# A change to a kernel

A Trainium2 kernel in Tile. Each change is traced through the code before it is run; then its result is given, and at the end why.

## The reference

~~~python
import numpy as np
def setup_inputs():
    m, k, n = 4096, 4096, 4096
    return {
        "a": np.random.randn(m, k).astype(np.float32),
        "b": np.random.randn(k, n).astype(np.float32),
        "bias": np.random.randn(n).astype(np.float32),
    }
def reference(a: np.ndarray, b: np.ndarray, bias: np.ndarray) -> np.ndarray:
    return np.tanh(np.matmul(a, b) + bias)
import numpy as _np_drawn
_drawn = setup_inputs
def setup_inputs():
    _np_drawn.random.seed(43460892)
    return _drawn()
~~~

## The kernel

This version passes the check below.

~~~python
from contextlib import ExitStack
import concourse.bass as bass
import concourse.tile as tile
from concourse import mybir
from concourse._compat import with_exitstack
from concourse.bass import ds
P = 128
QP = 32
NB = 512
NCW = 2 * NB
T = 16
TB = 4
TP = T // 2
PLAIN = 3
WARM = 8
fp32 = mybir.dt.float32
fp16 = mybir.dt.float16
bf16 = mybir.dt.bfloat16
ADD = mybir.AluOpType.add
SUB = mybir.AluOpType.subtract
MUL = mybir.AluOpType.mult
TANH = mybir.ActivationFunctionType.Tanh
COPY = mybir.ActivationFunctionType.Copy
PRODUCTS = {
    0: ("m2", "s2", "b11"),
    2: ("m5", "s5", "b22"),
    4: ("m3", "a11", "d3"),
    5: ("m1", "s1", "d1"),
    6: ("m4", "a22", "d4"),
    8: ("m6", "s6", "e6"),
    10: ("m7", "s7", "e7"),
}
SLOTS = 7
LEAD = 3
FIRST = {0: 6, 2: 0, 4: 4, 5: 5, 6: 2, 8: 8, 10: 10}
LAST = (ds(0, 384), ds(384, 128))
TWICE = {1: ("m3", "m4"), 2: ("m3", "m4"), 3: ("m3", "m4")}
TWO = {"m3": ("a11", "d3", "c", 0), "m4": ("a22", "d4", "d", 1), "m6": ("s6", "e6", "w", None)}
STREAMED = (1, 2, 3)
STREAM = ((1, 1), (0, 0), "d3", "d4", "d1", "e7", "e6")
PLACE = {
    "m3": {"s2": 0, "s5": 1, "s1": 2, "s6": 3, "s7": 0},
    "m4": {"s2": 1, "s5": 2, "s1": 0, "s6": 3, "s7": 1},
    "m6": {"s2": 0, "s5": 2, "s1": 1, "s6": 3, "s7": 2},
}
OVER = {"e6": (0, 1), "e7": (1, 0)}
HALF = (ds(0, NB // 2), ds(NB // 2, NB // 2))
QUADS = ("a11", "a12", "a21", "a22")
ORDER = "ABCCBAABCCBAABCCBAABCCBA"
ROWS = {"A": (0, 1), "B": (2, 3), "C": (4, 5)}
CTILES = (("e7_2", "e6_2"), ("e7_3", "e6_3"))
@with_exitstack
def kernel_body(
    ctx: ExitStack,
    tc: tile.TileContext,
    a: bass.AP,
    b: bass.AP,
    bias: bass.AP,
    out: bass.AP,
):
    nc = tc.nc
    M, K = a.shape
    K2, N = b.shape
    assert (M, K, K2, N) == (4096, 4096, 4096, 4096)
    NC = N // NCW
    NP = M // (2 * P)
    KQ = K // 4
    singles = ctx.enter_context(tc.tile_pool(name="singles", bufs=1))
    bops = ctx.enter_context(tc.tile_pool(name="bops", bufs=1))
    quads = ctx.enter_context(tc.tile_pool(name="quads", bufs=2))
    sums = ctx.enter_context(tc.tile_pool(name="sums", bufs=3))
    wide = ctx.enter_context(tc.tile_pool(name="wide", bufs=8))
    temps = ctx.enter_context(tc.tile_pool(name="temps", bufs=2))
    outs = ctx.enter_context(tc.tile_pool(name="outs", bufs=3))
    psum = ctx.enter_context(tc.tile_pool(name="psum", bufs=1, space=bass.MemoryType.PSUM))
    dram = ctx.enter_context(tc.tile_pool(name="dram", bufs=1, space=bass.MemoryType.DRAM))
    ctx.enter_context(tc.manual_schedule())
    def tt(out_, in0, in1, op):
        nc.vector.tensor_tensor(out=out_, in0=in0, in1=in1, op=op)
    zeros = singles.tile([P, NB], fp16, name="zeros")
    ident = singles.tile([P, P], fp16, name="ident")
    scratch = [dram.tile([P, 4, T, P], fp16, name=f"scratch_{i}") for i in range(NP)]
    def bank(n, s, what):
        two = items[n][2] is not None
        if what == "w":
            return banks[5 + 2 * (n % 2)]
        if what == "z":
            return banks[4 + 2 * (n % 2) + (s if two else 0)]
        return banks[(0 if what == "d" else 2) + (s if two else n % 2)]
    items = []
    for c in range(NC):
        order = list(range(NP)) if c % 2 == 0 else list(range(NP - 1, -1, -1))
        duo = tuple(order[:2])
        if c > 0:
            items += [(c, duo, 0, True), (c, duo, 1, True)]
        items += [(c, (i,), None, False) for i in order[2 if c else PLAIN:-2]]
        duo = tuple(reversed(order[-2:]))
        if c < NC - 1:
            items += [(c, duo, 0, False), (c, duo, 1, False)]
        else:
            items += [(c, (i,), None, False) for i in order[-2:]]
    early = {*range(5, NP)}
    partner, twos, streams = {}, {}, {}
    for c in TWICE:
        alone = [
            n for n, item in enumerate(items)
            if item[0] == c and item[2] is None and (c > 1 or item[1][0] in early)
        ]
        alone = alone[: len(alone) // 2 * 2]
        partner.update(zip(alone[::2], alone[1::2]))
        twos.update({n: [i for i in TWICE[c] if i == "m3" or n > alone[1]] for n in alone})
        if c in STREAMED:
            streams[c] = alone[2 : -2 if c == NC - 1 else None : 2]
            for n in streams[c]:
                twos[n].append("m6")
                twos[n + 1].append("m6")
    second = {v: k for k, v in partner.items()}
    def by_two(n, what):
        return what in twos.get(n, ())
    def alters(n):
        return by_two(n, "m6") and items[n + 2][2] is not None
    def again(n):
        return items[n][3]
    def stays(n):
        return n + 2 < len(items) and items[n + 2][3]
    def natural(n):
        c, pairs, part, _ = items[n]
        return not again(n) and (c == 0 or (c == 1 and pairs[0] not in early))
    def kept(n):
        c, pairs, part, _ = items[n]
        return natural(n) and (c == 1 or pairs[0] in early)
    nat, aset = {}, {}
    def load_nat(n, r):
        c, pairs, part, _ = items[n]
        for u in range(2):
            if n < LEAD:
                tl = wide.tile([P, 4, KQ // 2], fp16, name="nat", tag="wide")
                for q in (0, 2, 1, 3):
                    src = a[ds((2 * pairs[0] + r) * P, P), ds(q * KQ + u * KQ // 2, KQ // 2)]
                    nc.gpsimd.dma_start(
                        out=tl[ds(q * QP, QP), :, :],
                        in_=src.rearrange("(mb p) k -> p mb k", p=QP),
                    )
            elif part is None:
                tl = wide.tile([P, 2, KQ], fp16, name="nat", tag="wide")
                for q in (0, 2, 1, 3):
                    src = a[ds((2 * pairs[0] + r) * P + u * 2 * QP, 2 * QP), ds(q * KQ, KQ)]
                    nc.gpsimd.dma_start(
                        out=tl[ds(q * QP, QP), :, :],
                        in_=src.rearrange("(mb p) k -> p mb k", p=QP),
                    )
            else:
                tl = wide.tile([P, 4, KQ // 2], fp16, name="nat", tag="wide")
                for q in (0, 2, 1, 3):
                    src = a[ds((2 * pairs[u] + r) * P, P), ds(q * KQ + part * KQ // 2, KQ // 2)]
                    nc.gpsimd.dma_start(
                        out=tl[ds(q * QP, QP), :, :],
                        in_=src.rearrange("(mb p) k -> p mb k", p=QP),
                    )
            nat[n, r, u] = tl
    def quad(n, name):
        if name not in aset[n]:
            aset[n][name] = quads.tile([P, T, P], fp16, name=name, tag=name)
        return aset[n][name]
    def transpose(dst, src, lowest):
        nb, tb = src.shape[2], src.shape[3] // QP
        split = [(0, nb, "P mb b (t x) -> P mb b t x")]
        if lowest:
            split = [(0, 1, "P mb b (x t) -> P mb b t x"), (1, nb - 1, split[0][2])]
        for b0, n, order in split:
            if n:
                nc.vector.transpose(
                    dst[:, ds(b0 * tb, n * tb), :].rearrange(
                        "P (b t) (mb p) -> P mb b t p", t=tb, p=QP
                    ),
                    src[:, :, ds(b0, n), :].rearrange(order, t=tb),
                )
    def turn(n, name, u):
        c, pairs, part, _ = items[n]
        r, h = int(name[1]) - 1, int(name[2]) - 1
        src = nat[n, r, u].rearrange("P mb (b h k) -> P mb b h k", h=2, k=TB * QP)[:, :, :, h, :]
        if part is None and n >= LEAD:
            dst = quad(n, name)[:, :, ds(u * 2 * QP, 2 * QP)]
        else:
            dst = quad(n, name)[:, ds(u * TP, TP), :]
        transpose(dst, src, h == 0 and not part and not (u and n < LEAD))
    def stored(n, name):
        c, pairs, part, _ = items[n]
        i = QUADS.index(name)
        if part is None:
            return [(quad(n, name), scratch[pairs[0]][:, i, :, :])]
        return [
            (quad(n, name)[:, ds(s * TP, TP), :], scratch[p][:, i, ds(part * TP, TP), :])
            for s, p in enumerate(pairs)
        ]
    def keep(n, name):
        if kept(n):
            for here, there in stored(n, name):
                nc.sync.dma_start(out=there, in_=here)
    def fetch(n, name):
        for here, there in stored(n, name):
            nc.sync.dma_start(out=here, in_=there)
    def by_four(x):
        return x if len(x.shape) == 4 else x.rearrange("p (a b) m -> p a b m", b=TB)
    def asum(n, name, half=None):
        s = aset[n]
        x, y = {
            "s2": ("a21", "a22"), "s5": ("a12", "a11"), "s1": ("a22", "a11"),
            "s6": ("a21", "a11"), "s7": ("a22", "a12"),
        }[name]
        over = {"s6": "a21", "s7": "a12"}.get(name)
        if half == 1:
            pass
        elif name == "s6" and n in partner and by_two(n, "m6"):
            s[name] = side[:, :, ds(NB, NB)].rearrange("p a (b m) -> p a b m", m=P)
            tt(s[name], by_four(s[x]), by_four(s[y]), SUB)
            return
        elif over is None or stays(n):
            s[name] = sums.tile([P, T, P], fp16, name=name, tag="sum")
        else:
            s[name] = s[over]
        ts_ = ds(0, T) if half is None else ds(half * TP, TP)
        tt(s[name][:, ts_], s[x][:, ts_], s[y][:, ts_], SUB)
    bop, raw = {}, {}
    side = bops.tile([P, TB, NCW], fp16, name="side", tag="side")
    def new_bop(name, blk):
        if blk == 0 and name in ("b11", "e6"):
            bop[name, blk] = side[:, :, ds(0 if name == "b11" else NB, NB)]
        else:
            bop[name, blk] = bops.tile([P, TB, NB], fp16, name=f"{name}_{blk}", tag=f"{name}_{blk}")
        return bop[name, blk]
    def load_b(dst, c, blk, h, j, nt=TB):
        off = b.offset + (2 * blk + h) * TB * QP * N + c * NCW + j * NB
        dx, dt = (1, QP) if h or blk else (TB, 1)
        for t in range(0, TB, nt):
            for q in (0, 2, 1, 3):
                src = bass.AP(
                    tensor=b.tensor, offset=off + (q * KQ + t * dt) * N,
                    ap=[[dx * N, QP], [dt * N, nt], [1, NB]],
                )
                nc.gpsimd.dma_start(out=dst[ds(q * QP, QP), ds(t, nt)], in_=src)
    def load_raw(name, c, blk):
        raw[name, blk] = wide.tile([P, TB, NB], fp16, name=name, tag="wide")
        nt = TB // 2 if c == 2 and name == "b21" else TB
        load_b(raw[name, blk], c, blk, *((0, 1) if name == "b12" else (1, 0)), nt)
    def load_op(name, c, blk):
        load_b(new_bop(name, blk), c, blk, *((0, 0) if name == "b11" else (1, 1)))
    def bsum(name, blk):
        x, y, op = {
            "d3": ("b12", "b22", ADD), "d1": ("b11", "b22", SUB), "d4": ("b11", "b21", ADD),
            "e6": ("b11", "b12", ADD), "e7": ("b21", "b22", ADD),
        }[name]
        x, y = (bop[i, blk] if (i, blk) in bop else raw[i, blk] for i in (x, y))
        tt(new_bop(name, blk), x, y, op)
    bias_bc = singles.tile([P, NCW], fp32, name="bias_bc")
    def load_bias(c):
        nb = NB if c == NC - 1 else NCW
        for n0 in range(0, NCW, nb):
            src = bias[ds(c * NCW + n0, nb)]
            nc.sync.dma_start(
                out=bias_bc[:, ds(n0, nb)],
                in_=bass.AP(tensor=src.tensor, offset=src.offset, ap=[[0, P], *src.ap]),
            )
    def bias_parts():
        x = bops.tile([2 * QP, 2, NB], fp32, name="x", tag="d1_1")
        parts = bops.tile([2 * QP, 3, NB], bf16, name="parts", tag="d4_1")
        pick = bops.tile([2 * QP, 2, P], bf16, name="pick", tag="e6_1")
        nc.vector.memset(zeros, 0.0)
        nc.vector.memset(ident, 1.0)
        nc.vector.memset(x[:, 0], 0.0)
        nc.sync.dma_start(out=x[::QP, 0], in_=bias[:NCW].rearrange("(j n) -> j n", n=NB))
        nc.vector.memset(pick, 0.0)
        for j in range(2):
            nc.vector.memset(pick[ds(j * QP, 1), j], 1.0)
        return x, parts, pick
    def split_bias(i, x, parts, pick):
        if i == 0:
            nc.vector.tensor_scalar(
                out=parts[:, 0], in0=x[:, 0], scalar1=3e38, scalar2=-3e38,
                op0=mybir.AluOpType.min, op1=mybir.AluOpType.max,
            )
            tt(x[:, 1], x[:, 0], parts[:, 0], SUB)
        else:
            nc.vector.tensor_copy(parts[:, 1], x[:, 1])
            tt(parts[:, 2], x[:, 1], parts[:, 1], SUB)
    def spread_bias(x, parts, pick):
        ps = [psum.tile([P, NB], fp32, name="spread", tag=f"ps_{4 + j}") for j in range(2)]
        for i in range(3):
            for j in range(2):
                nc.tensor.matmul(ps[j], pick[:, j], parts[:, i], start=i == 0, stop=i == 2)
        for j in range(2):
            nc.scalar.copy(bias_bc[:, ds(j * NB, NB)], ps[j])
    state, asides = {}, {}
    def last_product(n, left, right):
        c, (pair,), part, _ = items[n]
        st = state[n, 0]
        for to, half, queue in ((st["v"], LAST[0], nc.sync), (st["w"], LAST[1], nc.scalar)):
            for t in range(T):
                nc.tensor.matmul(
                    to[:, half], aset[n][left][:, t, :], bop[right, t // TB][:, t % TB, half],
                    start=False, stop=t == T - 1, skip_group_check=True,
                )
            o = new_out()
            nc.scalar.activation(o[:, half], to[:, half], TANH)
            queue.dma_start(
                out=out[ds((2 * pair + 1) * P, P), ds(c * NCW + NB + half.start, half.size)],
                in_=o[:, half],
            )
    def product(n, what, left, right):
        c, pairs, part, _ = items[n]
        for s, pair in enumerate(pairs):
            st = state.setdefault((n, s), {})
            where = {"m2": "z", "m5": "z", "m1": "z", "m7": "z", "m3": "c", "m4": "d", "m6": "v"}[what]
            if n < LEAD:
                where = {"m1": "w", "m7": "w"}.get(what, where)
            st[where] = bank(n, s, where)
            ts_ = range(T) if part is None else range(TP)
            for i, t in enumerate(ts_):
                at = aset[n][left][:, t + s * TP, :]
                tb = t if part is None else part * TP + t
                bt = bop[right, tb // TB][:, tb % TB, :]
                nc.tensor.matmul(
                    st[where], at, bt,
                    start=(what == "m2" or n < LEAD and what == "m1") and i == 0, stop=i == len(ts_) - 1,
                    skip_group_check=True,
                )
            if n < LEAD:
                lead_after(n, what, st)
            else:
                after(n, s, what, st)
    def store(o, pair, r, c, j):
        nc.sync.dma_start(
            out=out[ds((2 * pair + r) * P, P), ds(c * NCW + j * NB, NB)], in_=o
        )
    def new_out():
        return outs.tile([P, NB], fp32, name="o", tag="o")
    def result(src, *where):
        o = new_out()
        nc.scalar.activation(o, src, TANH)
        store(o, *where)
    def after(n, s, what, st):
        c, pairs, part, _ = items[n]
        pair = pairs[s]
        first, last = part in (None, 0), part in (None, 1)
        if what == "m2":
            add21 = bias_bc[:, :NB] if first else asides[pair][0]
            add12 = bias_bc[:, NB:] if first else asides[pair][1]
            st["d"] = bank(n, s, "d")
            if by_two(n, "m4"):
                st["ds"] = temps.tile([P, NB], fp32, name="ds", tag="ds")
                tt(st["ds"], st["z"], add21, ADD)
            else:
                tt(st["d"], st["z"], add21, ADD)
            st["s"] = temps.tile([P, NB], fp32, name="s", tag="sc")
            tt(st["s"], st["z"], add12, SUB)
        elif what == "m5":
            st["c"] = bank(n, s, "c")
            if by_two(n, "m3"):
                tt(st["s"], st["z"], st["s"], SUB)
                if n in second:
                    twice_after(n, "m3")
            else:
                tt(st["c"], st["z"], st["s"], SUB)
        elif what == "m3":
            if last:
                st["cs"] = temps.tile([P, NB], fp32, name="cs", tag="sc")
                nc.scalar.copy(st["cs"], st["c"])
                if not first:
                    tt(st["cs"], st["cs"], asides[pair][2], ADD)
                result(st["c"], pair, 0, c, 1)
            else:
                asides[pair] = [
                    tl[:, i]
                    for tl in (wide.tile([P, 2, NB], fp32, name="aside", tag="wide") for _ in range(2))
                    for i in range(2)
                ]
                nc.scalar.copy(asides[pair][1], st["c"])
        elif what == "m1":
            if last:
                st["v"] = bank(n, s, "v")
                if n in partner:
                    twice(n, "m3", 2)
                if n < len(items) - 1:
                    tt(st["v"], st["cs"], st["z"], SUB)
                else:
                    st["w"] = bank(n - 1, s, "z")
                    for to, half in ((st["v"], LAST[0]), (st["w"], LAST[1])):
                        tt(to[:, half], st["cs"][:, half], st["z"][:, half], SUB)
            else:
                st["v"] = bank(n, s, "v")
                nc.scalar.activation(st["v"], st["z"], COPY, scale=-1.0)
        elif what == "m4":
            if last:
                st["ds"] = temps.tile([P, NB], fp32, name="ds", tag="ds")
                nc.scalar.copy(st["ds"], st["d"])
                if not first:
                    tt(st["ds"], st["ds"], asides[pair][3], ADD)
                result(st["d"], pair, 1, c, 0)
            else:
                nc.scalar.copy(asides[pair][0], st["d"])
        elif what == "m6":
            if last:
                result(st["v"], pair, 1, c, 1)
            else:
                nc.scalar.copy(asides[pair][2], st["v"])
        else:
            if last:
                if n in twos and n + 2 < len(items) and not again(n + 2) and not natural(n + 2):
                    fetch(n + 2, "a12")
                o = new_out()
                tt(o, st["ds"], st["z"], SUB)
                nc.scalar.activation(o, o, TANH)
                store(o, pair, 0, c, 0)
            else:
                nc.scalar.activation(asides[pair][3], st["z"], COPY, scale=-1.0)
    lefts, rights, away = [], {}, {}
    def new_right(what, *names):
        for name in names:
            rights[what, name] = wide.tile([P, TP, NB // 2], fp16, name="g", tag="wide")
    def new_lefts():
        lefts[:] = [
            tl[:, ds(i * TP, TP)]
            for tl in (wide.tile([P, T, P], fp16, name="h", tag="wide") for _ in range(2))
            for i in range(2)
        ]
    def quarter(what, r, j, i):
        return bop[TWO[what][1], 2 * r + i][:, :, HALF[j]]
    def twice_right(what, name):
        x, y, op = {
            "d1": ((0, 0), (1, 1), SUB), "d4": ((0, 0), (1, 0), ADD), "d3": ((0, 1), (1, 1), ADD),
            "e6": ((0, 0), (0, 1), ADD), "e7": ((1, 0), (1, 1), ADD),
        }[name]
        over = OVER.get(name)
        for i in range(2):
            if (what, name) in rights:
                to = rights[what, name][:, ds(i * TB, TB)]
            else:
                to = quarter(what, *over, i)
            tt(to, quarter(what, *x, i), quarter(what, *y, i), op)
    def move(what, c, out_):
        for name, (r, j) in OVER.items():
            if out_:
                away[what, c, name] = dram.tile([P, TP, NB // 2], fp16, name=f"away_{what}_{c}_{name}")
            for i in range(2):
                there = away[what, c, name][:, ds(i * TB, TB)]
                here = quarter(what, r, j, i)
                nc.sync.dma_start(*(there, here) if out_ else (here, there))
    def twice_left(n, what, name):
        left = TWO[what][0]
        p, q = (
            [by_four(aset[i][left])[:, ds(h * TP // TB, TP // TB)] for h in range(2)]
            for i in (n, partner[n])
        )
        x, y = {
            "s2": (q[0], q[1]), "s5": (p[1], p[0]), "s1": (q[1], p[0]),
            "s6": (q[0], p[0]), "s7": (p[1], q[1]),
        }[name]
        tt(by_four(lefts[PLACE[what][name]]), x, y, SUB)
    def twice_clear(n, what):
        where = TWO[what][2]
        for i, j in ((n, 1), (partner[n], 0)):
            nc.scalar.copy(bank(i, 0, where)[:, HALF[j]], zeros[:, HALF[0]])
    def twice(n, what, group):
        left_, right_, where, wh = TWO[what]
        p, q = bank(n, 0, where), bank(partner[n], 0, where)
        w = q[:, HALF[1]] if wh is None else banks[5 + 2 * (n % 2)][:, HALF[wh]]
        def one(to, left, right):
            over = OVER.get(right, right)
            for t in range(TP):
                if isinstance(left, str):
                    at = lefts[PLACE[what][left]][:, t]
                else:
                    at = by_four(aset[left[0]][left_])[:, left[1] * TP // TB + t // TB, t % TB]
                if (what, right) in rights:
                    bt = rights[what, right][:, t]
                else:
                    bt = quarter(what, *over, t // TB)[:, t % TB]
                nc.tensor.matmul(
                    to, at, bt, start=False, stop=t == TP - 1, skip_group_check=True
                )
            if what == "m6":
                pull()
        if group == 0 and what == "m6":
            one(p[:, HALF[1]], "s5", (1, 1))
            one(q[:, HALF[0]], "s2", (0, 0))
        elif group == 0:
            one(q[:, HALF[0]], "s2", (0, 0))
            one(p[:, HALF[1]], "s5", (1, 1))
        if group == 0:
            x = new_out()[:, HALF[0]]
            nc.scalar.copy(x, q[:, HALF[0]])
            tt(w, x, p[:, HALF[1]], ADD)
        elif group == 5:
            one(p[:, HALF[1]], (n, 0), "d3")
            one(q[:, HALF[0]], (partner[n], 1), "d4")
        elif group == 1:
            one(w, "s1", "d1")
            if what != "m6":
                one(q[:, HALF[0]], (partner[n], 1), "d4")
                one(p[:, HALF[1]], (n, 0), "d3")
            x = new_out()[:, HALF[0]]
            nc.scalar.copy(x, w)
            tt(p[:, HALF[0]], q[:, HALF[0]], x, SUB)
            tt(q[:, HALF[1]], p[:, HALF[1]], x, SUB)
        if group in (2, 3):
            one(p[:, HALF[0]], "s7", "e7")
        if group in (2, 4):
            one(q[:, HALF[1]], "s6", "e6")
        if group in (2, 3):
            twice_after(n, what)
        if group in (2, 4) and what != "m3":
            twice_after(partner[n], what)
    def twice_after(n, what):
        c, (pair,), part, _ = items[n]
        st = state[n, 0]
        if what == "m3":
            st["cs"] = temps.tile([P, NB], fp32, name="cs", tag="sc")
            tt(st["cs"], st["c"], st["s"], ADD)
            result(st["cs"], pair, 0, c, 1)
        elif what == "m6":
            o = new_out()
            nc.scalar.copy(o, st["v"])
            tt(o, o, bank(n, 0, "w"), ADD)
            nc.scalar.activation(o, o, TANH)
            store(o, pair, 1, c, 1)
        else:
            tt(st["ds"], st["ds"], st["d"], ADD)
            result(st["ds"], pair, 1, c, 0)
    forms, blocks, queue, pulled = {}, {}, [], [0]
    def put_form(c, name):
        forms[c, name] = dram.tile([P, TP, NB // 2], fp16, name=f"form_{c}_{STREAM.index(name)}")
        for i in range(2):
            here = ds(i * TB, TB)
            if isinstance(name, tuple):
                nc.gpsimd.dma_start(out=forms[c, name][:, here], in_=quarter("m6", *name, i))
        if not isinstance(name, tuple):
            stage = rights["m6", name] = rights["m4", ("d1", "d4", "d3")[STREAM.index(name) % 3]]
            twice_right("m6", name)
            nc.gpsimd.dma_start(out=forms[c, name], in_=stage)
            del rights["m6", name]
    def put_block(c, blk):
        blocks[c, blk] = dram.tile([P, TB, NB], fp16, name=f"block_{c}_{blk}")
        nc.gpsimd.dma_start(out=blocks[c, blk], in_=bop["e6", blk])
    def begin(c):
        queue.extend((c, name) for n in streams[c] for name in STREAM)
        for i in range(3):
            pull()
    def pull():
        if queue:
            c, name = queue.pop(0)
            pulled[0] += 1
            rights["m6", name] = bops.tile(
                [P, TP, NB // 2], fp16, name="form", tag=f"e6_{1 + pulled[0] % 3}"
            )
            nc.gpsimd.dma_start(out=rights["m6", name], in_=forms[c, name])
    def bring_block(c, blk):
        nc.gpsimd.dma_start(out=new_bop("e6", blk), in_=blocks[c, blk])
    def lead_bias(n):
        nc.scalar.copy(bank(n, 0, "d"), bias_bc[:, :NB])
    def set_aside(st):
        st["zs"] = temps.tile([P, NB], fp32, name="zs", tag="sc")
        nc.scalar.copy(st["zs"], st["z"])
    def lead_add(n):
        c, (pair,), part, _ = items[n]
        st = state[n, 0]
        if n == 0:
            set_aside(st)
        tt(st["d"], st["d"], st["zs"], ADD)
        st["ds"] = temps.tile([P, NB], fp32, name="ds", tag="ds")
        nc.scalar.copy(st["ds"], st["d"])
    def lead_after(n, what, st):
        c, (pair,), part, _ = items[n]
        if what == "m2":
            st["c"] = bank(n, 0, "c")
            tt(st["c"], bias_bc[:, NB:], st["z"], SUB)
            if n:
                set_aside(st)
        elif what == "m3":
            st["cs"] = temps.tile([P, NB], fp32, name="cs", tag="sc")
            nc.scalar.copy(st["cs"], st["c"])
            result(st["d"], pair, 1, c, 0)
        elif what == "m1":
            st["v"] = st["c"]
            tt(st["v"], st["cs"], st["w"], SUB)
        elif what == "m5":
            o = new_out()
            tt(o, st["cs"], st["z"], ADD)
            nc.scalar.activation(o, o, TANH)
            store(o, pair, 0, c, 1)
            tt(st["ds"], st["ds"], st["z"], SUB)
        elif what == "m6":
            result(st["v"], pair, 1, c, 1)
        elif what == "m7":
            o = new_out()
            tt(o, st["ds"], st["w"], SUB)
            nc.scalar.activation(o, o, TANH)
            store(o, pair, 0, c, 0)
    work = {}
    def at_slot(slot, f, *args):
        work.setdefault(slot, []).append((f, args))
    def prepare(n):
        s0 = SLOTS * (n - 1)
        part = items[n][2]
        if again(n):
            at_slot(s0, lambda: aset[n].update((i, aset[n - 2][i]) for i in QUADS))
        elif natural(n):
            loads = {0: (-5, -4), 1: (4, 5), 2: (6, 7)}.get(n, (s0 - 7, s0 - 4))
            for r in (1, 0):
                at_slot(loads[1 - r], load_nat, n, r)
                if n == 1 and r:
                    at_slot(loads[0], store_ends, "A")
            turns = {
                0: (("a22", (-2, -1)), ("a21", (-2, -1)), ("a11", (3, 3)), ("a12", (3, 4))),
                1: (("a22", (5, 6)), ("a21", (5, 6)), ("a11", (8, 9)), ("a12", (8, 9))),
                2: (("a22", (10, 10)), ("a21", (12, 12)), ("a11", (14, 14)), ("a12", (15, 15))),
                3: (("a22", (15, 15)), ("a21", (17, 17)), ("a11", (18, 18)), ("a12", (19, 19))),
            }.get(n, [(i, (s0 + x, s0 + y)) for i, (x, y) in {
                "a22": (0, 0), "a21": (2, 2), "a11": (3, 4), "a12": (5, 5)
            }.items()])
            for name, at in turns:
                at_slot(at[0], turn, n, name, 0)
            for name, at in turns:
                at_slot(at[1], turn, n, name, 1)
                if n == 0 and name == "a22":
                    at_slot(-1, asum, n, "s2", 0)
                if n:
                    at_slot(at[1], keep, n, name)
        else:
            behind = n - 2 in partner
            for name, at in (
                ("a22", 1 if behind and by_two(n - 2, "m4") else 0), ("a21", 1),
                ("a11", -1 if n in second else 0 if behind else 2), ("a12", 4),
            ):
                if name != "a12" or n - 2 not in twos:
                    at_slot(s0 + at, fetch, n, name)
        late = stays(n)
        end_ = n == len(items) - 1
        sums_at = {"s2": 4, "s5": 6, "s1": 9}
        sums_at["s6"] = 12 if late else 13 if end_ else 8
        sums_at["s7"] = 15 if late else 12 if end_ else 13
        if n == 0:
            at_slot(-1, asum, n, "s2", 1)
            sums_at = {"s1": 10, "s5": 11, "s6": 12, "s7": 13}
        elif n == 1:
            sums_at = {"s2": 6, "s1": 9, "s5": 9, "s6": 13, "s7": 15}
        elif n == 2:
            sums_at = {"s2": 6, "s1": 8, "s5": 9, "s6": 12, "s7": 13}
        elif n == 3:
            sums_at["s2"] = 3
        elif n - 2 in partner and by_two(n - 2, "m4"):
            sums_at["s2"] = 3
        if n - 2 in twos and n not in twos and part is None:
            sums_at["s5"] = 8
        if n in second and alters(second[n]):
            sums_at["s7"] = 11
        if by_two(n, "m6"):
            sums_at["s6"] = 10 if n in partner else 5
        for name, at in sums_at.items():
            at_slot(s0 + at, asum, n, name)
        if n < LEAD:
            at_slot(s0 + 11, lead_add, n)
            if n:
                at_slot(s0 + 4, lead_bias, n)
    def change(c, part, n):
        s0 = SLOTS * n
        blks = (2 * part, 2 * part + 1)
        for i, blk in enumerate(blks):
            at_slot(s0 + 1, load_op, "b11", c, blk)
            at_slot(s0 + 3, load_op, "b22", c, blk)
            at_slot(s0 + (4 if part else -3), load_raw, "b12", c, blk)
            at_slot(s0 + (8 if part else -2), load_raw, "b21", c, blk)
            s1 = s0 + 2 * part + i
            at_slot(s1 + 8, bsum, "d3", blk)
            at_slot(s1 + 9, bsum, "e6", blk)
            at_slot(s1 + 11, bsum, "d1", blk)
            at_slot(s1 + 12, bsum, "d4", blk)
            at_slot(s1 + 13, bsum, "e7", blk)
    mb = {}
    def opening_b(i, *js):
        for j in js or (0, 1):
            name = f"b{i % 2 + 1}{j + 1}"
            if i % 2 == j:
                load_op(name, 0, i // 2)
            else:
                load_raw(name, 0, i // 2)
    def right(kt, j):
        i, t = divmod(kt, TB)
        name = f"b{i % 2 + 1}{j + 1}"
        return (bop if i % 2 == j else raw)[name, i // 2][:, t, :]
    def down(m, j, k0, k1, fresh=False, stop=False):
        for kt in range(k0, k1):
            nc.tensor.matmul(
                mb[m % 4, j], aq[m, kt // T][:, kt % T, :], right(kt, j),
                start=fresh and kt == k0, stop=stop and kt == k1 - 1, skip_group_check=True,
            )
    aq = {}
    for h in range(2):
        for m in range(4):
            aq[m, h] = quads.tile([P, T, P], fp16, name=f"o{QUADS[m]}", tag=QUADS[m])
        for m in ROWS["C"]:
            aq[m, h] = bops.tile([P, T, P], fp16, name="ao", tag=CTILES[h][m - 4])
    rest = [(temps, "sc"), (temps, "ds"), (outs, "o"), (temps, "sc"), (temps, "ds"), (outs, "o"), (outs, "o")]
    taken = [0]
    def narrow(name):
        pool, tag = rest[taken[0] % len(rest)]
        taken[0] += 1
        return pool.tile([P, NB], fp32, name=name, tag=tag)
    spill = {}
    def put_aside(m, j):
        spill[m, j] = narrow("spill")
        nc.scalar.copy(spill[m, j], mb[m % 4, j])
    def bring_back(m, j):
        nc.scalar.copy(mb[m % 4, j], spill.pop((m, j)))
    def add_bias(m, aside):
        for j in range(2):
            to = spill[m, j] if aside else mb[m, j]
            tt(to, to, bias_bc[:, ds(j * NB, NB)], ADD)
    landed = {}
    def land(key, m, k0, nk, nrow=2):
        tl = sums.tile([P, 4 * nrow, nk * QP], fp16, name="land", tag="sum")
        for q in (0, 2, 1, 3):
            src = a[ds(m * P, nrow * P), ds(q * KQ + k0 * QP, nk * QP)]
            nc.gpsimd.dma_start(
                out=tl[ds(q * QP, QP)], in_=src.rearrange("(mb p) k -> p mb k", p=QP)
            )
        landed[key] = (tl, m, k0, nk)
    def turn_in(key, rows, k0=None, nk=None):
        tl, m0, l0, ln = landed[key]
        k0, nk = (l0, ln) if k0 is None else (k0, nk)
        for m in rows:
            src = tl[:, ds(4 * (m - m0), 4), ds((k0 - l0) * QP, nk * QP)]
            transpose(
                aq[m, k0 // T][:, ds(k0 % T, nk), :],
                src.rearrange("P mb (b k) -> P mb b k", k=min(nk, TB) * QP), k0 == 0,
            )
    def fill(n, w):
        ps = psum.tile([P, NB], fp32, name="warm", tag="ps_3")
        for i in range(n):
            nc.tensor.matmul(
                ps[:, ds(0, w)], zeros[:, :P], zeros[:, :w], start=i == 0, stop=i == n - 1
            )
    first = sums.tile([P, 4, 4, TB * QP], fp16, name="first", tag="sum")
    coarse = [bops.tile([P, 4, TB * QP], fp32, name="coarse", tag=t) for t in ("d3_1", "d3_2")]
    def load_first(m, queue, out_):
        src = a[ds(m * P, P), :].rearrange("p (q k) -> p q k", q=4)[:, :, ds(0, TB * QP)]
        queue.dma_start(out=out_, in_=src)
    load_first(0, nc.sync, coarse[0])
    load_first(1, nc.scalar, coarse[1])
    bias_tiles = bias_parts()
    fill(WARM, NB)
    load_first(2, nc.gpsimd, first[:, 2])
    nc.gpsimd.affine_select(
        out=ident, in_=ident, compare_op=mybir.AluOpType.is_equal, fill=0.0,
        base=0, pattern=[[-1, P]], channel_multiplier=1,
    )
    load_first(3, nc.gpsimd, first[:, 3])
    new_bop("b11", 0)
    raw["b12", 0] = side[:, :, ds(NB, NB)]
    for t in range(0, TB, 2):
        for q in (0, 2, 1, 3):
            src = bass.AP(
                tensor=b.tensor, offset=b.offset + (q * KQ + t) * N,
                ap=[[TB * N, QP], [N, 2], [1, NCW]],
            )
            nc.gpsimd.dma_start(out=side[ds(q * QP, QP), ds(t, 2), :], in_=src)
    land("C0", 4, 0, TP)
    opening_b(1)
    land("B1", 2, TB, TP)
    def turn_first(m, copy):
        if m < 2:
            copy(first[:, m], coarse[m])
        if m == 0:
            split_bias(0, *bias_tiles)
        tp = psum.tile([P, TB, P], fp16, name="tp", tag=f"ps_{4 + m}")
        for t in range(TB):
            nc.tensor.transpose(tp[:, t, :], first[:, m, :].rearrange("P q (x t) -> P t (q x)", t=TB)[:, t], ident)
        for t in range(0, TB, 2):
            copy(aq[m, 0][:, ds(t, 2), :], tp[:, ds(t, 2), :])
    turn_first(0, nc.vector.tensor_copy)
    fill(1, NB)
    turn_first(1, nc.scalar.copy)
    fill(3, NB)
    split_bias(1, *bias_tiles)
    turn_first(2, nc.vector.tensor_copy)
    fill(1, NB)
    turn_first(3, nc.scalar.copy)
    spread_bias(*bias_tiles)
    fill(2, NB)
    land("A1", 0, TB, TP)
    opening_b(2)
    for m in range(4):
        for j in range(2):
            mb[m, j] = psum.tile([P, NB], fp32, name=f"ps_{2 * m + j}", tag=f"ps_{2 * m + j}")
    banks = [mb[i] for i in ((3, 0), (0, 0), (2, 1), (1, 0), (2, 0), (0, 1), (3, 1), (1, 1))]
    ends = {}
    def end(m, j):
        if m in ROWS["C"]:
            if m not in ends:
                ends[m] = wide.tile([P, 2, NB], fp32, name="ends", tag="wide")
            o = ends[m][:, j]
        else:
            ends[m, j] = o = narrow("o") if m in ROWS["B"] or (m, j) == (0, 1) else new_out()
        nc.scalar.activation(o, mb[m % 4, j], TANH)
    def store_ends(g):
        for j in range(2):
            for m in reversed(ROWS[g]):
                nc.gpsimd.dma_start(
                    out=out[ds(m * P, P), ds(j * NB, NB)],
                    in_=ends[m][:, j] if g == "C" else ends[m, j],
                )
    def visit(v):
        g = ORDER[v]
        i = ORDER[:v].count(g)
        rows = ROWS[g]
        across = [(m, j) for j in range(2) for m in rows]
        if v == 0:
            for m in range(4):
                for j in range(2):
                    down(m, j, 0, 2, True)
        if i == 0 and g in "AB":
            for m, j in across:
                down(m, j, 2, TB, stop=True)
                if g == "A":
                    put_aside(m, j)
            return
        leaves = g != "B" and g != ORDER[v + 1]
        if i == 7:
            across = [(m, j) for j in range(2) for m in reversed(rows)]
        for m, j in across if v > 4 else [(m, j) for m in rows for j in range(2)]:
            down(m, j, TB * i, TB * (i + 1), i == 0, leaves or i == 7)
            if i == 7:
                end(m, j)
                if (m, j) == (3, 0):
                    lead_bias(0)
                if g == "B":
                    bring_back(*next(iter(spill)))
            elif leaves:
                put_aside(m, j)
            other = m + 4 if g == "A" else m - 4
            if leaves and i < 7 and (other, j) in spill:
                bring_back(other, j)
    def last_visit(j):
        for m in ROWS["A"]:
            down(m, j, 7 * TB, 8 * TB, stop=True)
            end(m, j)
    for slot, f, *args in (
        (-22, turn_in, "C0", (4, 5)),
        (-21, add_bias, 2, False), (-21, add_bias, 3, False),
        (-20, add_bias, 0, True), (-20, add_bias, 1, True),
        (-20, land, "C2", 4, TP, TP), (-20, opening_b, 3),
        (-19, turn_in, "B1", (2,), TB, 2), (-19, turn_in, "B1", (2,), TB + 2, 2),
        (-19, turn_in, "B1", (3,), TB, TB),
        (-18, turn_in, "A1", (0,), TB, 2), (-18, turn_in, "A1", (0,), TB + 2, 2),
        (-18, turn_in, "A1", (1,), TB, TB), (-18, turn_in, "A1", (0, 1), TP, TB),
        (-17, turn_in, "B1", (2, 3), TP, TB),
        (-17, land, "B3", 2, 3 * TB, TP), (-17, land, "A3", 0, 3 * TB, TP), (-17, opening_b, 4),
        (-17, add_bias, 4, True), (-17, add_bias, 5, True), (-17, bsum, "d4", 0),
        (-16, turn_in, "C2", (4, 5)),
        (-15, land, "C4", 4, T, TP), (-15, opening_b, 5),
        (-15, bsum, "d3", 0), (-15, bsum, "e6", 0), (-14, bsum, "d1", 0), (-14, bsum, "e7", 0),
        (-13, turn_in, "B3", (2, 3), 3 * TB, TB), (-13, turn_in, "B3", (2, 3), T, TB),
        (-13, turn_in, "A3", (0, 1), 3 * TB, TB), (-13, turn_in, "A3", (0, 1), T, TB),
        (-12, land, "B5", 2, 5 * TB, TP), (-12, land, "A5", 0, 5 * TB, TP), (-12, opening_b, 6),
        (-12, bsum, "d4", 1), (-12, bsum, "d3", 1), (-11, bsum, "e6", 1), (-11, bsum, "d1", 1),
        (-10, turn_in, "C4", (4, 5)), (-10, bsum, "e7", 1),
        (-9, land, "C6", 4, 6 * TB, TP), (-9, opening_b, 7),
        (-9, bsum, "d4", 2), (-8, bsum, "d3", 2), (-8, bsum, "e6", 2),
        (-7, turn_in, "B5", (2, 3)), (-7, turn_in, "A5", (0, 1)),
        (-6, land, "AB7", 0, 7 * TB, TB, 4),
        (-6, bsum, "d1", 2), (-6, bsum, "e7", 2),
        (-4, turn_in, "C6", (4, 5)),
        (-3, bsum, "d4", 3), (-3, bsum, "d3", 3), (-3, bsum, "d1", 3),
        (-2, turn_in, "AB7", (2, 3)),
        (0, turn_in, "AB7", (0, 1)), (0, bsum, "e6", 3), (1, bsum, "e7", 3),
        (0, store_ends, "B"), (7, store_ends, "C"),
    ):
        at_slot(slot, f, *args)
    for n in range(len(items)):
        aset[n] = {}
        prepare(n)
    for c in range(1, NC):
        n = next(n for n in range(len(items)) if items[n][0] == c)
        change(c, 0, n - 2)
        change(c, 1, n - 1)
        at_slot(SLOTS * (n - 1) + 3, load_bias, c)
    for c in TWICE:
        s0 = SLOTS * next(n for n in range(len(items)) if items[n][0] == c)
        at_slot(s0 + 10, rights.clear)
        at_slot(s0 + 10, new_right, "m3", "d1", "d4", "d3")
        for i, name in enumerate(("d1", "d4", "d3", "e6", "e7")):
            at_slot(s0 + 10 + i, twice_right, "m3", name)
        at_slot(s0 + 10, new_right, "m4", "d1")
        at_slot(s0 + 14, new_right, "m4", "d4", "d3")
        later = 0
        if c in STREAMED:
            later = 8
            for at, name in zip((15, 15, 15, 16, 17, 19, 20), STREAM):
                at_slot(s0 + at, put_form, c, name)
            for blk in range(4):
                at_slot(s0 + 21, put_block, c, blk)
                at_slot(SLOTS * streams[c][-1] + 15, bring_block, c, blk)
            at_slot(s0 + 30, begin, c)
        for at, name in ((15 + later, "d1"), (16 + later, "d4"), (17 + later, "d3"), (28, "e6"), (29, "e7")):
            at_slot(s0 + at, twice_right, "m4", name)
        at_slot(s0 + 14, new_lefts)
        if c < NC - 1:
            s1 = SLOTS * max(n for n in partner if items[n][0] == c)
            for what, there, back in (("m3", 6, 13 if c == 1 else 6), ("m4", 10, 14)):
                at_slot(s0 + there, move, what, c, True)
                at_slot(s1 + back, move, what, c, False)
    groups = {}
    for n in partner:
        s0 = SLOTS * n
        for name, at in (("s2", 1), ("s5", 1), ("s1", 2), ("s6", 3), ("s7", 4)):
            at_slot(s0 + at, twice_left, n, "m3", name)
        at_slot(s0 + 2, twice_clear, n, "m3")
        groups.setdefault(s0 + 2, []).append((n, "m3", 0))
        groups.setdefault(s0 + 4, []).append((n, "m3", 1))
        if by_two(n, "m6"):
            for name, at in (("s5", 7), ("s2", 8), ("s1", 10), ("s6", 10), ("s7", 10)):
                at_slot(s0 + at, twice_left, n, "m6", name)
            at_slot(s0 + 8, twice_clear, n, "m6")
            groups[s0 + 9] = [(n, "m6", 0)]
            groups[s0 + 10] = [(n, "m6", 5)]
            groups[s0 + 12] = [(n, "m6", 1)]
            groups[s0 + (13 if alters(n) else 14)] = [(n, "m6", 2)]
        if by_two(n, "m4"):
            for name, at in (("s2", 4), ("s5", 5), ("s1", 6), ("s6", 6), ("s7", 7)):
                at_slot(s0 + at, twice_left, n, "m4", name)
            at_slot(s0 + 5, twice_clear, n, "m4")
            groups[s0 + 6] = [(n, "m4", 0)]
            groups[s0 + 7] = [(n, "m4", 1)]
            if partner[n] == len(items) - 1:
                groups[s0 + 8] = [(n, "m4", 3)]
                groups[s0 + 13] = [(n, "m4", 4)]
            else:
                at = 9 if by_two(n, "m6") else 8
                groups.setdefault(s0 + at, []).append((n, "m4", 2))
    for slot in range(1 - len(ORDER), SLOTS * len(items) + 4):
        for f, args in work.get(slot, ()):
            f(*args)
        if slot < 0:
            visit(slot + len(ORDER) - 1)
        elif slot == 3:
            last_visit(0)
            last_visit(1)
        for pos, p in PRODUCTS.items():
            n, r = divmod(slot - pos, SLOTS)
            if p[0] == "m7" and alters(second.get((slot - 6) // SLOTS)):
                n, r = divmod(slot - 6, SLOTS)
            elif p[0] == "m7" and r == 0 and alters(second.get(n)):
                continue
            if r == 0 and 0 <= n < len(items):
                if n < LEAD:
                    product(n, *PRODUCTS[FIRST[pos]])
                elif p[0] in ("m3", "m4", "m6") and by_two(n, p[0]):
                    pass
                elif n < len(items) - 1 or p[0] not in ("m6", "m7"):
                    product(n, *p)
                elif p[0] == "m6":
                    product(n, *PRODUCTS[10])
                else:
                    last_product(n, *PRODUCTS[8][1:])
        for group in groups.get(slot, ()):
            twice(*group)
_INS = ['a', 'b', 'bias']
_OUTS = [((4096, 4096), 'float32')]
def kernel(**inputs):
    import numpy as _np
    import concourse.bacc as _bacc
    import concourse.tile as _tile
    from concourse import mybir as _mybir
    from concourse.bass_utils import run_bass_kernel_spmd as _run
    nc = _bacc.Bacc("TRN2", target_bir_lowering=False, num_devices=1)
    arrays, args = {}, []
    for name in _INS:
        a = _np.ascontiguousarray(inputs[name])
        if a.dtype.kind in "iu":
            a = a.astype(_np.int64)
        arrays[f"in_{name}_dram"] = a
        args.append(nc.dram_tensor(f"in_{name}_dram", a.shape, _mybir.dt.from_np(a.dtype), kind="ExternalInput").ap())
    for i, (shape, dtype) in enumerate(_OUTS):
        dt = _mybir.dt.from_np(_np.dtype(dtype))
        args.append(nc.dram_tensor(f"out_{i}_dram", shape, dt, kind="ExternalOutput").ap())
    with _tile.TileContext(nc) as tc:
        kernel_body(tc, *args)
    r = _run(nc, [arrays], core_ids=[0])
    got = tuple(r.results[0][f"out_{i}_dram"] for i in range(len(_OUTS)))
    return got[0]
~~~

## The check

Each version is built for the chip and then run in the instruction-level simulator with its race detector on. The run must end, and the outputs must be finite and agree with the reference within bounds. A version can fail by a data race, a semaphore race, a deadlock, NaN or inf, wrong values, a read of memory that it has not written, or a refusal by the build. The simulator fills memory that was never written with NaN and refuses most reads of bytes that still belong to an earlier tile. Tile gives a tile its slot at its first write; tiles of one tag take their slots in the order in which the code first writes them, while other ready work may be reordered; a deadlock over slots is found when the kernel is built.

## Change 1, to the kernel above

~~~diff
--- before.py
+++ after.py
@@ -68,7 +68,8 @@
     singles = ctx.enter_context(tc.tile_pool(name="singles", bufs=1))
     bops = ctx.enter_context(tc.tile_pool(name="bops", bufs=1))
     quads = ctx.enter_context(tc.tile_pool(name="quads", bufs=2))
-    sums = ctx.enter_context(tc.tile_pool(name="sums", bufs=3))
+    sums = ctx.enter_context(tc.tile_pool(name="sums", bufs=2))
+    spare = ctx.enter_context(tc.tile_pool(name="spare", bufs=1))
     wide = ctx.enter_context(tc.tile_pool(name="wide", bufs=8))
     temps = ctx.enter_context(tc.tile_pool(name="temps", bufs=2))
     outs = ctx.enter_context(tc.tile_pool(name="outs", bufs=3))
@@ -110,15 +111,13 @@
         partner.update(zip(alone[::2], alone[1::2]))
         twos.update({n: [i for i in TWICE[c] if i == "m3" or n > alone[1]] for n in alone})
         if c in STREAMED:
-            streams[c] = alone[2 : -2 if c == NC - 1 else None : 2]
+            streams[c] = alone[2:-2:2]
             for n in streams[c]:
                 twos[n].append("m6")
                 twos[n + 1].append("m6")
     second = {v: k for k, v in partner.items()}
     def by_two(n, what):
         return what in twos.get(n, ())
-    def alters(n):
-        return by_two(n, "m6") and items[n + 2][2] is not None
     def again(n):
         return items[n][3]
     def stays(n):
@@ -200,6 +199,13 @@
     def fetch(n, name):
         for here, there in stored(n, name):
             nc.sync.dma_start(out=here, in_=there)
+    turns = [0]
+    def new_sum(shape, dt, name, n=None):
+        pool = sums
+        if not by_two(n, "m6"):
+            turns[0] += 1
+            pool = spare if turns[0] % 3 == 0 else sums
+        return pool.tile(shape, dt, name=name, tag="sum")
     def by_four(x):
         return x if len(x.shape) == 4 else x.rearrange("p (a b) m -> p a b m", b=TB)
     def asum(n, name, half=None):
@@ -216,7 +222,7 @@
             tt(s[name], by_four(s[x]), by_four(s[y]), SUB)
             return
         elif over is None or stays(n):
-            s[name] = sums.tile([P, T, P], fp16, name=name, tag="sum")
+            s[name] = new_sum([P, T, P], fp16, name, n)
         else:
             s[name] = s[over]
         ts_ = ds(0, T) if half is None else ds(half * TP, TP)
@@ -506,9 +512,16 @@
             one(p[:, HALF[0]], "s7", "e7")
         if group in (2, 4):
             one(q[:, HALF[1]], "s6", "e6")
-        if group in (2, 3):
+        if group in (2, 3) and what != "m6":
             twice_after(n, what)
-        if group in (2, 4) and what != "m3":
+        if group in (2, 4) and what == "m4":
+            twice_after(partner[n], what)
+        if group == 6:
+            for i in (n, partner[n]):
+                state[i, 0]["o"] = new_out()
+                nc.scalar.copy(state[i, 0]["o"], state[i, 0]["v"])
+        if group == 7:
+            twice_after(n, what)
             twice_after(partner[n], what)
     def twice_after(n, what):
         c, (pair,), part, _ = items[n]
@@ -518,8 +531,7 @@
             tt(st["cs"], st["c"], st["s"], ADD)
             result(st["cs"], pair, 0, c, 1)
         elif what == "m6":
-            o = new_out()
-            nc.scalar.copy(o, st["v"])
+            o = st["o"]
             tt(o, o, bank(n, 0, "w"), ADD)
             nc.scalar.activation(o, o, TANH)
             store(o, pair, 1, c, 1)
@@ -543,15 +555,15 @@
         nc.gpsimd.dma_start(out=blocks[c, blk], in_=bop["e6", blk])
     def begin(c):
         queue.extend((c, name) for n in streams[c] for name in STREAM)
-        for i in range(3):
+        for i in range(4):
             pull()
     def pull():
         if queue:
             c, name = queue.pop(0)
             pulled[0] += 1
-            rights["m6", name] = bops.tile(
-                [P, TP, NB // 2], fp16, name="form", tag=f"e6_{1 + pulled[0] % 3}"
-            )
+            i = pulled[0] % 4
+            pool, tag = (bops, f"e6_{i}") if i else (spare, "sum")
+            rights["m6", name] = pool.tile([P, TP, NB // 2], fp16, name="form", tag=tag)
             nc.gpsimd.dma_start(out=rights["m6", name], in_=forms[c, name])
     def bring_block(c, blk):
         nc.gpsimd.dma_start(out=new_bop("e6", blk), in_=blocks[c, blk])
@@ -651,8 +663,6 @@
             sums_at["s2"] = 3
         if n - 2 in twos and n not in twos and part is None:
             sums_at["s5"] = 8
-        if n in second and alters(second[n]):
-            sums_at["s7"] = 11
         if by_two(n, "m6"):
             sums_at["s6"] = 10 if n in partner else 5
         for name, at in sums_at.items():
@@ -717,7 +727,7 @@
             tt(to, to, bias_bc[:, ds(j * NB, NB)], ADD)
     landed = {}
     def land(key, m, k0, nk, nrow=2):
-        tl = sums.tile([P, 4 * nrow, nk * QP], fp16, name="land", tag="sum")
+        tl = new_sum([P, 4 * nrow, nk * QP], fp16, "land")
         for q in (0, 2, 1, 3):
             src = a[ds(m * P, nrow * P), ds(q * KQ + k0 * QP, nk * QP)]
             nc.gpsimd.dma_start(
@@ -739,7 +749,7 @@
             nc.tensor.matmul(
                 ps[:, ds(0, w)], zeros[:, :P], zeros[:, :w], start=i == 0, stop=i == n - 1
             )
-    first = sums.tile([P, 4, 4, TB * QP], fp16, name="first", tag="sum")
+    first = new_sum([P, 4, 4, TB * QP], fp16, "first")
     coarse = [bops.tile([P, 4, TB * QP], fp32, name="coarse", tag=t) for t in ("d3_1", "d3_2")]
     def load_first(m, queue, out_):
         src = a[ds(m * P, P), :].rearrange("p (q k) -> p q k", q=4)[:, :, ds(0, TB * QP)]
@@ -923,7 +933,8 @@
             groups[s0 + 9] = [(n, "m6", 0)]
             groups[s0 + 10] = [(n, "m6", 5)]
             groups[s0 + 12] = [(n, "m6", 1)]
-            groups[s0 + (13 if alters(n) else 14)] = [(n, "m6", 2)]
+            groups[s0 + 14] = [(n, "m6", 6), (n, "m6", 2)]
+            groups[s0 + 15] = [(n, "m6", 7)]
         if by_two(n, "m4"):
             for name, at in (("s2", 4), ("s5", 5), ("s1", 6), ("s6", 6), ("s7", 7)):
                 at_slot(s0 + at, twice_left, n, "m4", name)
@@ -946,10 +957,6 @@
             last_visit(1)
         for pos, p in PRODUCTS.items():
             n, r = divmod(slot - pos, SLOTS)
-            if p[0] == "m7" and alters(second.get((slot - 6) // SLOTS)):
-                n, r = divmod(slot - 6, SLOTS)
-            elif p[0] == "m7" and r == 0 and alters(second.get(n)):
-                continue
             if r == 0 and 0 <= n < len(items):
                 if n < LEAD:
                     product(n, *PRODUCTS[FIRST[pos]])
~~~

### Trace

1. Hunks, in order.
- `sums` goes from 3 to 2 buffers; a one-buffer pool `spare` is added, tag "sum".
- `streams[c]` becomes `alone[2:-2:2]` for every c; `alters` is removed.
- `new_sum` is added: an item with "m6" in `twos` always takes `sums`; any other call counts `turns`, and every third takes `spare`.
- `asum`, `land` and `first` allocate through it.
- `twice`: the m6 ending moves to groups 6 and 7, with `state[..]["o"]`.
- `begin` pulls four forms; `pull` rotates over e6_1, e6_2, e6_3 and `spare` "sum".
- The `alters` slots for s7, group 2 and m7 go. Group 6 joins slot s0+14 before group 2; group 7 is at s0+15.

2. Space. A sum is 16·128·2 = 4096 bytes per partition. `land` is 8·256·2, or 16·128·2 for AB7, `first` is 4·4·128·2, and a form is 8·256·2; all are 4096. Two `sums` buffers plus one `spare` equal the old three, so the total is unchanged.

3. Items, by hand.
- c=0: `order[3:-2]` gives n=0..10, then a duo at 11, 12.
- c=1: again 13, 14; singles 15..26; duo 27, 28.
- c=2: again 29, 30; singles 31..42; duo 43, 44.
- c=3: again 45, 46; then 47..60.

For c=1, pairs 13..5 are early, so `alone` is 15..22 and `streams[1]` is 17, 19. For c=2, `alone` is 31..42 and `streams[2]` is 33, 35, 37, 39. For c=3 the streams stay 49..57. The old `alters` held among stream heads only for 41 (items[43] has a part). Since 41 is no longer a stream, its removal is consistent.

4. Do plain m6 products for items 21 and 41 find e6 restored? `bring_block` is at 7·19+15=148 and 7·39+15=288. Their m6 products are at 147+8=155 and 287+8=295. `side` is last read as s6 at s0+10, before s0+15. The restored blocks precede their readers.

5. Are two `sums` buffers enough inside m6 items? With S=7n, s2 is written at S-3 or S-4 and read by m2 at S; s5 at S-1, read at S+2; s1 at S+2, read at S+5. s1 replaces s2 (read at S), the next s2 (S+3 or S+4) replaces s5 (read at S+2), and the next s5 (S+6) replaces s1 (read at S+5). Each replacement follows the last read.

6. Form order. `STREAM` is (1,1), (0,0), d3, d4, d1, e7, e6. Groups 0, 5, 1 and 2 consume exactly that order, and each m6 `one` ends in `pull()`. With a lead of four over four buffers, form k+4 replaces form k just after its matmuls. A key recurs seven forms later, so none is overwritten in `rights` too early.

7. The m6 ending. Group 6 copies `st["v"]` of both items to outs tiles on ScalarE, before group 2's matmuls. Group 2 writes p's HALF[0] and q's HALF[1] of the "w" banks, and `twice_after` adds `bank(n, 0, "w")` at s0+15. The new `o` is a written fp32 SBUF tile, and only one input of the add is PSUM, which is legal for VectorE. The copy reads v, completed by the m6 group's preceding ordinary accumulation, under the same bank names as before. Two `o` tiles are held across one slot with three outs buffers; this is narrower than before, but leaves one.

8. `spare` now has two kinds of user: every third counted sum, and every fourth form. Can a sum be assigned to it while a form there still has a later read? The counts decide this.
- Opening: `first`, C0, B1, A1, C2, B3, A3, C4, B5, A5, C6, AB7 make 12.
- n=0..10 allocate s2, s5, s1: 33, total 45.
- 11, 12 satisfy `stays`, so s6 and s7 are also allocated: 10, total 55.
- 13, 14: 6, total 61. 15, 16: 6, total 67.
- 17..20 have m6 and are not counted.
- 21, 22: 73. 23..26: 85. 27, 28 (`stays`): 95. 29, 30: 101. 31, 32: 107.
- 33..40 have m6 and are not counted.

9. First stream end, c=1. Fourteen forms are pulled; `spare` takes pulls 4, 8 and 12. Pull 12 is the fifth form of stream 19, d1, read by group 1 at 133+12=145. Item 21's s2 at 143 is turn 68, so it goes to `sums`. Its s5 is turn 69, `spare`, written at slot 146, after 145. Here the phases just miss each other.

10. Second stream end, c=2. Pulls 15..42 are made, and pull 40 goes to `spare`. Pull 40 is the 26th of the 28, the fifth form of stream 39: d1. It is pulled after pull 36's form is used in group 0 at slot 273+9=282. Its reader is `one(w, "s1", "d1")` in group 1 at 273+12=285.

Item 41's s2 is turn 108, and 108 % 3 = 0, so it takes `spare`. Item 39 is in `partner` and has m4, so `sums_at["s2"] = 3` and the slot is 280+3=283. Its first write therefore falls between the d1 form's write and that form's only reads.

11. Can VectorE merely wait there until the matmuls finish? In slot 283, `asum(41, "s2")` was entered by `prepare`, before the later loop over `partner` entered `twice_left(39, "m6", "s1")`, also at 273+10=283. The d1 matmuls use that very s1 in `lefts`. In written order VectorE waits for `spare`. `spare` waits for the d1 matmuls, and they wait for a VectorE subtraction behind the waiting one. That is a cycle. The body enters `tc.manual_schedule()`, which suggests written order is kept; its definition is not printed. Only reordering of that later subtraction would break the cycle.

12. c=3 is not needed for the verdict. No unwritten bytes or bank conflict were found earlier. The slot cycle at 283 is fixed by the counts and met when scheduling allocates item 41's s2, before any simulation. The forecast is a deadlock over the single `spare` slot, found at build; the remaining doubt is whether the scheduler may move the s1 subtraction ahead.

Verdict before the run: it deadlocks (chance of passing: 10 in 100).

### Result

The version deadlocked.

~~~text
DeadlockException: Deadlock detected!
Tile s2_8990 (needed by I-8991, InstTensorTensor from kernel.py::80) is waiting for a slot of tag 'sum' of pool 'spare' (bufs=1); all of that tag's slots are held by form_8951.
If the tiles on a line above must be live at the same time, raise bufs= for their tag or give some of them another tag.
  line 992, in kernel: with _tile.TileContext(nc) as tc:
~~~

## Trying a fix

Steps 10 and 11 found it: `s2_8990` is item 41's s2, turn 108, and `form_8951` is pull 40 in `spare`. Sums written behind a stream's last pair must avoid `spare`; items n with "m6" at n - 2 (21, 22, 41, 42, 59, 60) are exactly those.

~~~diff
--- before.py
+++ after.py
@@ -203,5 +203,5 @@
     def new_sum(shape, dt, name, n=None):
         pool = sums
-        if not by_two(n, "m6"):
+        if n is None or not any(by_two(i, "m6") for i in (n, n - 2)):
             turns[0] += 1
             pool = spare if turns[0] % 3 == 0 else sums
~~~

Item 41's s2 now replaces item 40's s5, read at slot 282, in `sums`. Each skipped pair drops six turns, a multiple of three, so later items keep their phase. Items 43 to 46 still reuse a buffer three sums later. The c=3 forms enter `spare` at 345, after item 48's s1 is read at 341. No space is added. A fault in the moved m6 ending, hidden until now, remains the main risk. Chance of passing: 85 in 100.

The patched version passed the check.

The run confirms that the slot cycle is gone; the patched version was not run on a chip. The patch cures the fault and keeps the four-form rotation. The six items after the streams now share the two `sums` buffers and give up `spare`. They are not all that have "m6" at n - 2: items 19, 20, 35 to 40 and 51 to 58 do too, but these have "m6" themselves and took `sums` already. "must avoid `spare`" is too strong: item 42's s2, for one, is written at 291, after the form's last read at 285. Keeping only item 41's s2 out of `spare`, with its turn still counted, may be a narrower place to mend, untested alone.

## Why change 1 failed

The rule comes from the message and the code: a tile that needs a full tag waits until its holder is released, and where written order is kept, as here under `tc.manual_schedule()`, the release must not depend on work placed behind that wait on the same engine. Before the change no form and sum could meet: all forms rotated through the `bops` tags e6_1 to e6_3, and the three "sum" buffers belonged to `sums`.

On a chip. The build stops while the instructions are being ordered, so no program exists and nothing reaches a chip.

The trace in hindsight. The forecast was right. Step 10 decided it, with the count in step 8 and the order in step 11, and these hold. Step 7 is false where it says v is "completed by the m6 group's preceding ordinary accumulation": for these items the plain m6 product is skipped, and v's last writer is the VectorE `tt(st["v"], st["cs"], st["z"], SUB)` in `after`. Step 11 left open whether the s1 subtraction could move ahead, since the definition of `tc.manual_schedule()` is not printed; in this build it did not break the cycle. The trace named no second fault, and the patched version met none in the check.

To carry over. When a tag is shared by two rotations that count separately, run both counters to the end of each stream, including the items that begin preparing before it ends. Where a tile asks for a slot before its holder's last read, the wait alone is harmless; check that this read does not depend on work placed behind the wait.
